# A change to a kernel

A Trainium2 kernel in raw Bass. Each change is traced through the code before it is run; then its result is given, and at the end why.

## The inputs

From the reference program:

~~~python
D_MODEL = 1024
BATCH = 1
SEQ = 128
DEPTH = 2
DEC_BATCH = 1
DEC_SEQ = 256
PAST_LEN = 128
GRID_W = 64
N_MIXERS = 2
N_DIFF = (DEPTH + 1) // 2
N_MLA = DEPTH // 2
N_MOD = 9
D_FF = 2816
DIFF_HEADS = 8
DIFF_HD = 64
DIFF_VD = 2 * DIFF_HD
MLA_HEADS = 16
MLA_NOPE = 64
MLA_ROPE = 32
MLA_QK = MLA_NOPE + MLA_ROPE
MLA_VD = 64
Q_RANK = 768
KV_RANK = 256
ROPE_THETA = 10000.0
EPS = 1e-6
Q_BLOCK = 128
DIFF_SCALE = DIFF_HD ** -0.5
MLA_SCALE = MLA_QK ** -0.5
kernel_name = "diffmla_macaron_adaln_prefix_step"
~~~

The reference program's inputs, by name, type and shape:

~~~text
x_prompt: float32 [1, 128, 1024]
x_sample: float32 [1, 256, 1024]
c: float32 [1, 1024]
cache_diff_k: float32 [1, 1, 128, 8, 2, 64]
cache_diff_v: float32 [1, 1, 128, 8, 128]
cache_mla_ckv: float32 [1, 1, 128, 256]
cache_mla_kpe: float32 [1, 1, 128, 32]
c_ctx: float32 [1024]
w_mod: float32 [2, 1024, 9216]
b_mod: float32 [2, 9216]
norm_g: float32 [2, 3, 1024]
ffn_w_in: float32 [2, 2, 1024, 5632]
ffn_w_out: float32 [2, 2, 2816, 1024]
diff_w_qkv: float32 [1, 1024, 3072]
diff_q_norm: float32 [1, 64]
diff_k_norm: float32 [1, 64]
diff_lambda: float32 [1, 4, 64]
diff_subln: float32 [1, 128]
diff_w_o: float32 [1, 1024, 1024]
mla_w_down: float32 [1, 1024, 1056]
mla_q_a_norm: float32 [1, 768]
mla_kv_a_norm: float32 [1, 256]
mla_w_q_up: float32 [1, 768, 1536]
mla_w_kv_up: float32 [1, 256, 2048]
mla_q_norm: float32 [1, 96]
mla_k_norm: float32 [1, 96]
mla_w_o: float32 [1, 1024, 1024]
~~~

## The kernel

This version passes the check below. Parts that the changes do not touch are left out, as marked.

~~~python
import math
from contextlib import ExitStack
import concourse.bass as bass
from concourse import mybir
import numpy as np
F32 = mybir.dt.float32
F32R = mybir.dt.float32r
ALU = mybir.AluOpType
ACT = mybir.ActivationFunctionType
AX = mybir.AxisListType
D = 1024
FF = 2816
P = 128
KD = D // P
KF = FF // P
T = 384
# ... lines 17 to 20 left out
NB = T // P
EPS = 1e-6
# ... lines 23 to 69 left out
def build_step(nc, d, o):
    ctx = ExitStack()
    with ctx:
        def sem(name):
            return ctx.enter_context(nc.semaphore(name))
# ... lines 75 to 92 left out
        sqacc = sb("sqacc", [P, T])
        square = sb("square", [P, T])
        wshift = sb("wshift", [P, 2, 4])
        var = sb("var", [P, NB])
        rstd = sb("rstd", [P, NB])
        std = sb("std", [P, NB])
# ... lines 99 to 103 left out
        ones = sb("ones", [P, P])
        ident = sb("ident", [P, P])
        epsc = sb("epsc", [P, 1])
        nhalf = sb("nhalf", [P, 8])
# ... lines 108 to 126 left out
        cond = sb("cond", [P, 2, D], where=early)
        ffn = ExitStack()
        wm = sb("wm", [P, WM_SLOTS, D], where=ffn)
        mod_prod = sb("mod_prod", [P, D], where=ffn)
# ... lines 131 to 141 left out
        with ExitStack() as part:
            v_all = sb("v_all", [P, 4, D], where=part)
            dqT = sb("dqT", [P, DIFF_HEADS, T], where=part)
            dkT = sb("dkT", [P, DIFF_HEADS, 4 * P], where=part)
            with ExitStack() as part2:
                qn = sb("qn", [P, NB, D], where=part2)
                kn = sb("kn", [P, 4, D], where=part2)
# ... lines 149 to 164 left out
        with ExitStack() as part:
            mv_all = sb("mv_all", [P, 4, D], where=part)
# ... lines 167 to 189 left out
        cn = mkT_flat[:, 0:NB * D].rearrange("p (b c) -> p b c", b=NB)
        cks = mkT_flat[:, NB * D:NB * (D + KV_RANK)].rearrange("p (b c) -> p b c", b=NB)
# ... lines 192 to 200 left out
        squares_all = wm[:].rearrange("p a b -> p (a b)")[:, 0:KD * T].rearrange("p (k t) -> p k t", k=KD)
# ... lines 202 to 205 left out
        ps = ctx.enter_context(nc.psum_tensor("ps", [P, 8, ROW], F32))
# ... lines 207 to 230 left out
        dve_consts = sem("dve_consts")
        cond_ready = sem("cond_ready")
        out_ready = sem("out_ready")
        x_squared = sem("x_squared")
        x_done = sem("x_done")
# ... lines 236 to 243 stand in the diff
        half_hi = sem("half_hi")
        half_lo = sem("half_lo")
        raw_used = sem("raw_used")
        blk_tmp = sem("blk_tmp")
# ... lines 248 to 250 left out
        bc_ready = sem("bc_ready")
        h_tmp = sem("h_tmp")
# ... lines 253 to 262 left out
        rb_ready = sem("rb_ready")
# ... lines 264 to 337 left out
                return arr[3 * i + (0 if i == 0 else -2):]
            return arr[i] if name in ("in", "out", "wo") else arr
        norms = [("in", 0), ("qkv", 0), ("in", 1), ("in", 2), ("down", 0), ("in", 3)]
        ffns = [("in", i) for i in range(4)]
# ... lines 342 to 348 stand in the diff
        HALF_NO = {n: i for i, n in enumerate((0, 1, 2, PHASE["out", 0][0] + 2 * KD + 1, PHASE["wo", 0][0] + 1,
                                               PHASE["wo", 0][0] + 3, PHASE["in", 1][0] + 3, PHASE["in", 2][0] + 3,
                                               PHASE["out", 2][0] + 2 * KD + 1, PHASE["wo", 1][0],
# ... lines 352 to 357 stand in the diff
                on_act = k % 2 == 0 if n in DEFER else n in PLAIN and k == 1
                CTX_COUNT[n, k] = (on_act, 1 + sum(1 for a, _ in CTX_COUNT.values() if a == on_act))
# ... lines 360 to 367 stand in the diff
            return (hx_hi, hx_lo) if n == 3 else (xg_hi, xg_lo)
        def xg_val(n, k):
            return KD * DEFER[n] + k + 1
        def temp(n, k):
# ... lines 372 to 426 left out
        def mla_pieces(u):
            return PIECES[(u // 2) % 2]
        def mla_exps(u):
            return 6 * (u // 4) + (2, 4, 5, 6)[u % 4]
# ... lines 431 to 437 stand in the diff
            return 16 * (q // WM_SLOTS + 1)
        block = ctx.enter_context(nc.Block())
        @block.sync
        def _(sp):
# ... lines 442 to 454 left out
            for k in range(KD):
# ... lines 456 to 458 left out
                elif k == 2:
# ... lines 460 to 462 left out
            sp.wait_ge(ss_ready, 1)
# ... lines 464 to 489 left out
        def _(pool):
            nc.gpsimd.memset(condT, 0.0).then_inc(condT_zero, 1)
            nc.gpsimd.memset(ident[:], 0.0).then_inc(pool_consts, 1)
            nc.gpsimd.memset(ones[:], 1.0).then_inc(pool_consts, 1)
            pool.wait_ge(pool_consts, 2)
# ... lines 495 to 502 stand in the diff
                                        ALU.pow).then_inc(orin_ready, 1)
                pool.wait_ge(orin_ready, h + 1)
                if h >= 2:
                    pool.wait_ge(oT_ready, h - 1)
# ... lines 507 to 510 left out
        def _(act):
            def high(n):
# ... lines 513 to 517 left out
                nc.scalar.activation(w_hi[:, slot, 0:width], w_raw[:, slot, 0:width], ACT.Copy).then_inc(w_hi_done, 1)
            def high_of(name, i, k):
                high(PHASE[name, i][0] + k)
            def high_half(n, half):
                slot = n % SLOTS
                act.wait_ge(w_loaded[slot], 16 * (n // SLOTS + 1))
                if n >= SLOTS:
                    act.wait_ge(panel_used, n - SLOTS + 1)
                cols = half_cols(n, half)
                nc.scalar.activation(w_hi[:, slot, cols], w_raw[:, slot, cols], ACT.Copy).then_inc(
# ... lines 528 to 534 stand in the diff
                act.wait_ge(h_tmp, lat_val(n, k))
                if n == 0:
                    act.wait_ge(gains, 2 * k + 2)
                nc.scalar.activation(temp(n, k)[:, LAT], temp(n, k)[:, LAT], ACT.Identity, bias=shift,
                                     scale=gm).then_inc(h_lat, 1)
            def contexts(n, k, gm, shift):
                act.wait_ge(h_tmp, lat_val(n, k))
                nc.scalar.activation(temp(n, k)[:, CTX], temp(n, k)[:, CTX], ACT.Identity, bias=shift,
                                     scale=gm).then_inc(h_ctx_act, 1)
            def h_high(n, k):
                act.wait_ge(h_lat, lat_val(n, k))
                act.wait_ge(*context_done(n, k))
                nc.scalar.activation(h_hi[:, k, :], temp(n, k), ACT.Copy).then_inc(h_hi_done, 1)
            def norm(n, layer, part):
                shift = 72 * layer + 24 * part
                i = PLAIN[n]
                root(n)
# ... lines 552 to 561 left out
                    h_high(n, k)
                    if k == (5 if n == 1 else KD - 1):
                        high_of(*norms[n], 2)
            def first_norm():
# ... lines 566 to 571 stand in the diff
                    elif k == KD // 2:
                        act.wait_ge(x_in, 16)
                    nc.scalar.activation(squares_all[:, k, :], x[:, k, :], ACT.Square).then_inc(x_squared, 1)
                def copied(k):
# ... lines 576 to 578 left out
                    nc.scalar.activation(rowm[:, k % 2, :], ps[:, rows_bank(k), 0:2 * P],
                                         ACT.Copy).then_inc(rows_copied, 1)
                def normed(k):
                    latents(0, k, gmul[:, k, 1:2], modc[:, k, 1:2])
# ... lines 583 to 593 stand in the diff
                h_high(0, 0)
                copied(2)
                h_high(0, 1)
                to_tile(2)
                h_high(0, 2)
                high_half(1, 0)
                high_half(1, 1)
                for k in range(3, KD):
# ... lines 602 to 607 stand in the diff
                act.wait_ge(shift_ready, 2 * DEFER[n] + 1)
                for s, seg in SEGS:
                    ins = nc.scalar.activation(xg_of(n)[0][:, k, seg], x[:, k, seg], ACT.Copy, scale=gmul[:, k, s:s + 1])
                ins.then_inc(xg_hi_done, 1)
            def late_norm(f, n, layer, part):
                shift = 72 * layer + 24 * part
                base = PHASE["in", f][0]
                root(n)
                high(base + 2)
                nc.scalar.activation(var[:], var[:], ACT.Silu)
                act.wait_ge(bc_ready, n + 1)
                nc.scalar.activation(sqacc[:], ps[:, 6, 0:T], ACT.Copy).then_inc(rb_ready, 1)
                for k in range(KD):
                    latents(n, k, gmul[:, k, 1:2], modc[:, shift + k, 1:2])
                    if k % 2 == 0:
                        contexts(n, k, gmul[:, k, 0:1], modc[:, shift + k, 0:1])
                    if n == 3:
# ... lines 625 to 631 left out
                for m in range(2):
                    act.wait_ge(scaled_out, 2 * DEFER[n] + m + 1)
                    for s, seg in SEGS:
                        ins = nc.scalar.activation(sg[:, m, seg], sg[:, m, seg], ACT.Silu, bias=wshift[:, m, s:s + 1])
                    ins.then_inc(silu_done, 1)
                for m in range(2):
                    act.wait_ge(prod_ready, KF * f + m + 1)
                    nc.scalar.activation(g_hi[:, m, :], prod[:, m, :], ACT.Copy).then_inc(g_hi_done, 1)
            def squares(rb, k):
                act.wait_ge(x_done, rb + k + 1)
                if k > 1:
                    act.wait_ge(sq_added, adds(rb // KD + 1, k - 1))
                nc.scalar.activation(square[:] if k else sqacc[:], x[:, k, :], ACT.Square).then_inc(x_squared, 1)
            def ffn_in(f, start=0):
                base = PHASE["in", f][0]
                for m in range(start, KF):
                    if m > 0:
                        high(base + m + 2)
                    act.wait_ge(panel_used, base + m + 1)
                    nc.scalar.activation(sg[:, m % 2, :], ps[:, bank_pair(m), 0:T], ACT.Silu).then_inc(silu_done, 1)
                    act.wait_ge(prod_ready, KF * f + m + 1)
                    nc.scalar.activation(g_hi[:, m, :], prod[:, m % 2, :], ACT.Copy).then_inc(g_hi_done, 1)
            def ffn_out(f, late=None):
                base = PHASE["out", f][0]
                if f < 3:
                    nc.scalar.activation(var[:], var[:], ACT.Sqrt)
                for j in range(2 * KD):
                    if base + j + 2 < PANELS and j < 2 * KD - 1:
                        high(base + j + 2)
                    if j == 2 * KD - 1 and f in (0, 2):
                        high_half(base + j + 2, 0)
                    if j % 2 and f < 3:
                        squares(RES_BASE["out", f], j // 2)
                        if late:
                            xg_high(late, j // 2)
                if f == 1:
                    high(base + 2 * KD + 1)
                elif f < 3:
                    high_half(base + 2 * KD + 1, 1)
            def wo(l, late):
                base = PHASE["wo", l][0]
                nc.scalar.activation(var[:], var[:], ACT.Sqrt)
                for j in range(4):
                    if 0 < j < 3 and (l or j == 2):
                        high(base + j + 2)
                    for k in (2 * j, 2 * j + 1):
                        if l == 0 and j == 1:
                            high_half(base + 3, k - 2)
                        squares(RES_BASE["wo", l], k)
# ... lines 681 to 683 left out
            def diff():
# ... lines 685 to 701 left out
                def head_roots(c):
                    act.wait_ge(red_done, c + 1)
                    nc.scalar.activation(rms[:, 0:24], ssq[:, 0:24], ACT.Sqrt, bias=epsc[:, 0:1],
                                         scale=1.0 / DIFF_HD).then_inc(rms_done, 1)
                def evac_turn(i):
                    act.wait_ge(tr_ready, i + 1)
                    nc.scalar.activation(ddst(TURN_SEQ[i]), ps[:, 6 + i % 2, :].rearrange("p (h t) -> p h t", h=4),
                                         ACT.Copy).then_inc(tr_done, 1)
                def values_of(half, blk, bank):
                    nc.scalar.activation(v_all[:, 1 + blk, half * ROW:(half + 1) * ROW], ps[:, bank, :],
                                         ACT.Copy).then_inc(v_done, 1)
                def evac_aT(u):
# ... lines 714 to 717 left out
                    nc.scalar.activation(aT[:, u % 2, 0:n], ps[:, 6, 0:n], ACT.Copy).then_inc(at_done, 1)
# ... lines 719 to 723 left out
                def out_head(h):
                    act.wait_ge(oT_ready, h + 1)
                    nc.scalar.activation(wo_from(0, h)[0], ps[:, 6, 0:T], ACT.Copy,
                                         scale=subg[:, 0:1]).then_inc(oT_hi, 1)
                act.wait_ge(dve_consts, 1)
# ... lines 729 to 761 left out
                for u in range(U + 3):
                    if u == 0:
                        high_of("wo", 0, 0)
                    elif u == 2:
                        act.wait_ge(v_block, 1)
                        values_of(1, 0, V_BANK[0])
                    elif u == 6:
                        high_half(PHASE["wo", 0][0] + 1, 0)
                        high_half(PHASE["wo", 0][0] + 1, 1)
                    elif u == 8:
# ... lines 772 to 788 left out
            def mla():
                def rounded(j):
                    act.wait_ge(cT_ready, j + 1)
                    act.wait_ge(panel_used, PHASE["down", 0][0] + (5 if j < 4 else 6))
                    if j >= 6:
                        nc.scalar.activation(ckvo[:, j - 6, :], ps[:, C_BANK[j], CTX], ACT.Copy,
                                             scale=gdown[:, j:j + 1]).then_inc(ckv_out, 1)
                    nc.scalar.activation(h_hi[:, j, :], ps[:, C_BANK[j], 0:T], ACT.Copy,
# ... lines 797 to 803 left out
                def q_roots(c):
# ... lines 805 to 807 left out
                    for b in range(NB):
                        ins = nc.scalar.activation(rms[:, 4 * b:4 * b + 4], ssq[:, 4 * b:4 * b + 4], ACT.Sqrt,
# ... lines 810 to 821 left out
                def key_roots(half):
                    act.wait_ge(mred_done, 5 + half)
                    nc.scalar.activation(rms[:, 0:32], ssq[:, 0:32], ACT.Sqrt, bias=epsc[:, 0:1],
                                         scale=1.0 / QK).then_inc(mrms_done, 1)
                def values(half, slot):
# ... lines 827 to 830 left out
                    nc.scalar.activation(mv_all[:, slot, half * ROW:(half + 1) * ROW], ps[:, V_BANKS[half][slot], :],
                                         ACT.Copy).then_inc(mv_done, 1)
                def evac(t):
                    act.wait_ge(mtr_ready, TURN_COUNT[t])
                    src = ps[0:QK, TURN_BANK[t], :].rearrange("p (h t) -> p h t", h=4)
                    if t < 12:
                        nc.scalar.activation(mdst(t), src, ACT.Copy).then_inc(mtr_act, 1)
                    else:
                        act.wait_ge(kgain_ready, 1)
                        nc.scalar.activation(mdst(t), src, ACT.Copy, scale=kgain[:, 0:1]).then_inc(mtr_act, 1)
# ... lines 841 to 843 left out
                nc.scalar.activation(cn[:, :, 0:DOWN], ps[:, 0:3, 0:DOWN], ACT.Copy).then_inc(cn_done, 1)
# ... lines 845 to 847 left out
                nc.scalar.activation(cn[:, :, DOWN:2 * DOWN], ps[:, 3:6, 0:DOWN], ACT.Copy).then_inc(cn_done, 1)
# ... lines 849 to 853 left out
                nc.scalar.activation(cn[:, 2, 2 * DOWN:D], ps[:, 2, 0:D - 2 * DOWN], ACT.Copy).then_inc(cn_done, 1)
                nc.scalar.activation(cn[:, 0:2, 2 * DOWN:D], ps[:, 6:8, 0:D - 2 * DOWN], ACT.Copy).then_inc(cn_done, 1)
# ... lines 856 to 861 left out
                nc.scalar.activation(kvstd[:], dss[:, :, 2], ACT.Sqrt, bias=epsc[:, 0:1],
# ... lines 863 to 922 left out
                def evac_aT(u):
# ... lines 924 to 927 left out
                    nc.scalar.activation(maT[:, u % 4, 0:n], ps[:, 4 + u % 2, 0:n], ACT.Copy).then_inc(mat_done, 1)
# ... lines 929 to 945 left out
            nc.scalar.activation(cond[:], cond[:], ACT.Silu).then_inc(cond_ready, 1)
# ... lines 947 to 975 left out
        def _(v):
            nc.vector.memset(hn[:, 0, :], 0.0).then_inc(zeros_ready, 1)
            nc.vector.memset(epsc[:], EPS).then_inc(dve_consts, 1)
            nc.vector.memset(nhalf[:], -0.5).then_inc(dve_consts, 1)
# ... lines 980 to 987 left out
            def low_half(n, half):
                slot = n % SLOTS
                cols = half_cols(n, half)
                if half:
                    v.wait_ge(w_hi_done, n + 1)
                else:
                    v.wait_ge(half_hi, HALF_NO[n] + 1)
                nc.vector.tensor_tensor(w_lo[:, slot, cols], w_raw[:, slot, cols],
                                        w_hi[:, slot, cols].bitcast(F32), ALU.subtract).then_inc(
                                            w_lo_done if half else half_lo, 1)
# ... lines 998 to 1016 left out
            def one_plus_scale(layer, part, ks):
                scale = 72 * layer + 24 * part + 8
                gain(nc.vector.scalar_tensor_tensor(gmul[:, ks], modc[:, scale + ks.start:scale + ks.stop, :], 1.0,
                                                    norm_g[:, 3 * layer + part, ks], ALU.add, ALU.mult))
            def norm_gains(layer, part):
                shift = 72 * layer + 24 * part
                v.wait_ge(mod_step, 2 * (shift + 16 - FIRST_MODS))
                gain(nc.vector.tensor_tensor(modc[:, shift:shift + 16, :], modc[:, shift:shift + 16, :],
                                             bmod[:, shift:shift + 16, :], ALU.add))
                one_plus_scale(layer, part, slice(0, KD))
            def residual_gains(layer, part, factor):
                gate = 72 * layer + 24 * part + 16
                v.wait_ge(mod_step, 2 * (gate + 8 - FIRST_MODS))
# ... lines 1030 to 1049 stand in the diff
                nc.vector.tensor_scalar(temp(n, k)[:, CTX], temp(n, k)[:, CTX], gmul[:, k, 0:1],
                                        modc[:, shift + k, 0:1], ALU.mult, ALU.add).then_inc(h_ctx, 1)
            def h_low(n, k):
                v.wait_ge(h_hi_done, lat_val(n, k))
                nc.vector.tensor_tensor(h_lo[:, k, :], temp(n, k), h_hi[:, k, :].bitcast(F32),
                                        ALU.subtract).then_inc(h_lo_done, 1)
            def first_norm():
# ... lines 1057 to 1074 stand in the diff
                low_half(0, 0)
                scaled(0, 0)
                context(0, 0, 0)
                scaled(0, 1)
                low_half(0, 1)
                gains_of(1)
                context(0, 1, 0)
                scaled(0, 2)
                h_low(0, 0)
                scaled(0, 3)
                gains_of(2)
# ... lines 1086 to 1088 left out
                low_half(1, 0)
                low_half(1, 1)
                for k in range(3, KD):
                    gains_of(k)
                    context(0, k, 0)
                    if k + 1 < KD:
                        if k - 3 < RAW:
                            v.wait_ge(raw_used, k - 2)
                        scaled(0, k + 1)
                    h_low(0, k)
                low_half(2, 0)
                low_half(2, 1)
            def norm(n, layer, part):
                shift = 72 * layer + 24 * part
                i = PLAIN[n]
                def rows(b):
                    return slice(b * P, (b + 1) * P)
                def block_scaled(b):
                    if b == 0:
                        v.wait_ge(bc_first, i + 1)
                    else:
                        v.wait_ge(bc_ready, n + 1)
                    src = ps[:, 3, 0:P] if b == 0 else ps[:, 6, rows(b)]
                    nc.vector.tensor_tensor(temp(n, 0)[:, rows(b)], x[:, 0, rows(b)], src, ALU.mult).then_inc(blk_tmp, 1)
                def block_full(b):
                    c = 1 if b < 2 else 0
                    v.wait_ge(blk_tmp, NB * i + b + 1)
                    nc.vector.tensor_scalar(temp(n, 3)[:, rows(b)], temp(n, 0)[:, rows(b)], gmul[:, 0, c:c + 1],
                                            modc[:, shift, c:c + 1], ALU.mult, ALU.add).then_inc(blk_full, 1)
# ... lines 1118 to 1122 left out
                reciprocal(n)
# ... lines 1124 to 1128 left out
                scaled(n, 1)
# ... lines 1130 to 1133 left out
                for k in range(2, KD):
                    scaled(n, k)
                    h_low(n, k - 1)
                    context(n, k, shift)
                    if k == 3:
                        low_half(PHASE[norms[n]][0] + 1, 1)
# ... lines 1140 to 1158 left out
            def scale_out(f, n, m):
# ... lines 1160 to 1163 left out
                nc.vector.tensor_tensor(sg[:, m, :], ps[:, bank, 0:T], sqacc[:], ALU.mult)
                nc.vector.tensor_tensor(prod[:, m, :], ps[:, bank + 1, 0:T], sqacc[:], ALU.mult).then_inc(scaled_out, 1)
            def late_norm(f, n, layer, part):
# ... lines 1167 to 1169 left out
                for k in range(KD):
                    scaled(n, k)
# ... lines 1172 to 1177 left out
                    elif k == 5:
                        low_half(base + 3, 0)
                h_low(n, KD - 1)
                low_half(base + 3, 1)
                scale_out(f, n, 1)
                for m in range(2):
                    v.wait_ge(silu_done, KF * f + m + 1)
                    for s, seg in SEGS:
                        ins = nc.vector.scalar_tensor_tensor(prod[:, m, seg], prod[:, m, seg],
                                                             wshift[:, m, 2 + s:3 + s], sg[:, m, seg],
                                                             ALU.add, ALU.mult)
# ... lines 1189 to 1193 left out
            def add_square(rb, k):
                v.wait_ge(x_squared, KD + rb + k + 1)
                if k > 1:
                    v.wait_ge(sq_added, adds(rb // KD + 1, k - 1))
                nc.vector.tensor_tensor(sqacc[:], sqacc[:], square[:], ALU.add).then_inc(sq_added, 1)
            def update(k, bank, final=False):
                for s, seg in reversed(SEGS):
                    ins = nc.vector.scalar_tensor_tensor(x[:, k, seg], ps[:, bank, seg], gres[:, k, s:s + 1],
                                                         x[:, k, seg], ALU.mult, ALU.add)
# ... lines 1203 to 1222 left out
            def ffn_out(f, layer, part, after, late=None):
# ... lines 1224 to 1243 left out
                if late:
                    add_square(rb, KD - 1)
                    xg_low(late, KD - 1)
                    reciprocal(late)
                    low(base + 2 * KD + 1)
                elif after:
                    low_half(base + 2 * KD + 1, 0)
            def wo(l, after, late):
# ... lines 1252 to 1255 left out
                if l == 0:
# ... lines 1257 to 1265 left out
                    low_half(base + 3, 0)
                    add_square(rb, 2)
                    xg_low(late, 2)
                    low_half(base + 3, 1)
# ... lines 1270 to 1285 left out
                reciprocal(late)
# ... lines 1287 to 1292 left out
            def rope(X, groups, half, off, blk):
# ... lines 1294 to 1305 left out
                step(nc.vector.tensor_tensor(X, a1, b1, ALU.add))
            def diff():
                step(nc.vector.tensor_scalar(gq[:, 0, :], gq[:, 0, :], DIFF_SCALE, None, ALU.mult))
                step(nc.vector.tensor_scalar(subg[:], subg[:], 1.0 - LAM_INIT, None, ALU.mult))
                for c in range(4):
# ... lines 1311 to 1314 left out
                    nc.vector.tensor_reduce(ssq[:, 0:24].rearrange("p (b g) -> p b g", b=NB),
                                            sq3[:].rearrange("p b (g e) -> p b g e", g=8), AX.X,
                                            ALU.add).then_inc(red_done, 1)
                    v.wait_ge(rms_done, c + 1)
                    step(nc.vector.reciprocal(rinv[:, 0:24], rms[:, 0:24]))
# ... lines 1320 to 1341 left out
                step(nc.vector.tensor_scalar(neglam[:, 0:1], neglam[:, 1:2], -LAM_INIT, None, ALU.add))
# ... lines 1343 to 1350 left out
                def mix(u):
                    n = len(pieces(u))
                    v.wait_ge(exp_done, exps_upto(u, 2))
                    step(nc.vector.reciprocal(ri[:, u % 3, 0:n], sums(u, 1)))
# ... lines 1355 to 1358 left out
                    for j, (qb, at, slots) in enumerate(pieces(u)):
                        cols = slice(at, at + len(slots) * P)
                        ins = nc.vector.scalar_tensor_tensor(a[:, u % 2, cols], e[:, u % 3, 1, cols],
                                                             ri2[:, u % 3, j:j + 1], e[:, u % 3, 0, cols], ALU.mult,
                                                             ALU.add)
# ... lines 1364 to 1372 left out
                def out_variance(h):
                    step(nc.vector.scalar_tensor_tensor(esq[:, h % 2, :], drs[:, h % 4, 0, :], EPS, drs[:, h % 4, 0, :], ALU.mult,
                                                        ALU.mult))
                    v.wait_ge(osq_done, 3 * h + 3)
                    nc.vector.scalar_tensor_tensor(ovar[:, h % 2, :], oss[:, h % 2, :], 1.0 / DIFF_VD, esq[:, h % 2, :], ALU.mult,
                                                   ALU.add).then_inc(ovar_ready, 1)
# ... lines 1379 to 1387 left out
                for u in range(U + 3):
# ... lines 1389 to 1394 left out
                    if u == 8:
                        low_half(PHASE["wo", 0][0] + 1, 0)
                    elif u == 13:
                        low_half(PHASE["wo", 0][0] + 1, 1)
# ... lines 1399 to 1404 left out
                    elif u == 15:
# ... lines 1406 to 1408 left out
            def square_latent(n):
                lo, hi = ((0, DOWN), (DOWN, Q_RANK), (Q_RANK, D))[n]
# ... lines 1411 to 1419 left out
            def rope_heads(t4):
# ... lines 1421 to 1433 left out
                return nc.vector.tensor_tensor(X, a1, b1, ALU.add)
            def mla():
# ... lines 1436 to 1448 left out
                def q_sums(c):
                    v.wait_ge(msq_done, c + 1)
                    nc.vector.tensor_reduce(ssq[:, 0:12].rearrange("p (b g) -> p b g", b=NB),
                                            msq3[:, :, 0:T].rearrange("p b (g e) -> p b g e", g=4), AX.X,
                                            ALU.add).then_inc(mred_done, 1)
                def q_scaled(c):
                    b0 = 3 * (c % 2)
                    v.wait_ge(mrms_done, c + 1)
                    step(nc.vector.reciprocal(rinv[:, 0:12], rms[:, 0:12]))
# ... lines 1458 to 1470 left out
                def key_sums(half):
                    v.wait_ge(msq_done, 5 + half)
                    step(nc.vector.tensor_reduce(ssq[:, 0:32].rearrange("p (b g) -> p b g", b=4),
                                                 msq4.rearrange("p b (g e) -> p b g e", g=8), AX.X, ALU.add))
                    s4 = ssq[:, 0:32].rearrange("p (b g) -> p b g", b=4)
                    nc.vector.tensor_tensor(s4, s4, kpss[:].unsqueeze(2).to_broadcast([P, 4, 8]),
                                            ALU.add).then_inc(mred_done, 1)
                def key_inverse(half):
                    v.wait_ge(mrms_done, 5 + half)
                    step(nc.vector.reciprocal(rinv[:, 0:32], rms[:, 0:32]))
# ... lines 1481 to 1508 left out
                nc.vector.tensor_copy(kpe[:, 3, :], ps[:, 2, D - 2 * DOWN:DOWN]).then_inc(kpe_ready, 1)
                v.wait_ge(cn_done, 4)
                nc.vector.tensor_copy(kpe[:, 1:3, :], ps[:, 6:8, D - 2 * DOWN:DOWN]).then_inc(kpe_ready, 1)
                square_latent(1)
                square_latent(2)
                step(nc.vector.tensor_tensor(dtot[:], dss[:, :, 0], dss[:, :, 1], ALU.add))
                nc.vector.tensor_scalar(qeps[:], dtot[:], EPS / Q_RANK, EPS * EPS, ALU.mult,
                                        ALU.add).then_inc(qeps_ready, 1)
# ... lines 1517 to 1520 left out
                step(nc.vector.reciprocal(kvr[:], kvstd[:]))
                nc.vector.tensor_tensor(cks, cn[:, :, Q_RANK:D], kvr[:].unsqueeze(2).to_broadcast([P, NB, KV_RANK]),
# ... lines 1523 to 1537 left out
                step(nc.vector.tensor_reduce(kpss[:], kps[:], AX.X, ALU.add))
# ... lines 1539 to 1573 left out
                def scale(u):
                    n = len(mla_pieces(u))
                    v.wait_ge(mexp_done, mla_exps(u))
                    step(nc.vector.reciprocal(ri[:, u % 4, 0:n], rs[:, u % 4, 0:n]))
# ... lines 1578 to 1588 left out
                for u in range(U + 6):
# ... lines 1590 to 1595 left out
                    elif u == 3:
                        low_half(PHASE["wo", 1][0], 0)
                    elif u == 9:
                        low_half(PHASE["wo", 1][0], 1)
# ... lines 1600 to 1618 left out
            nc.vector.tensor_reduce(lams[:], lamt, AX.X, ALU.add).then_inc(lam_step, 1)
# ... lines 1620 to 1636 left out
        def _(pe):
            def mm3(out, l_hi, l_lo, r_hi, r_lo, first, last):
                nc.tensor.matmul(out, l_hi, r_hi, start=first, stop=False)
                nc.tensor.matmul(out, l_hi, r_lo, start=False, stop=False)
# ... lines 1641 to 1653 stand in the diff
                    pe.wait_ge(x_squared, KD * (n + 1))
                    for b in range(NB):
                        mm = nc.tensor.matmul(ps[:, 4 + b, T:T + 1], square[:, b * P:(b + 1) * P], ones[:, 0:1],
# ... lines 1657 to 1666 stand in the diff
                for b in range(NB):
                    mm = nc.tensor.matmul(ps[:, 6, b * P:(b + 1) * P], rstd[:, b:b + 1].to_broadcast([P, P]),
                                          ident[:], start=True, stop=True)
                mm.then_inc(bc_ready, 1)
            def fill(count):
                for _ in range(count):
                    nc.tensor.matmul(ps[:, 2, 0:P], ident[:], ones[:], start=True, stop=True)
# ... lines 1674 to 1677 left out
            def norm(n):
                pe.wait_ge(small_in, 32)
                sum_squares(n)
                warm(1)
                fill(1)
                broadcast(n)
# ... lines 1684 to 1686 left out
            def ffn_in(f, n):
# ... lines 1688 to 1699 left out
                if n in DEFER:
                    pe.wait_ge(w_lo_done, base + 1)
                    for k in range(KD):
                        pe.wait_ge(xg_lo_done, xg_val(n, k))
                        mm = early(0, k)
                        if k == SUMS_AFTER[n]:
                            sum_squares(n)
                        elif k == SUMS_AFTER[n] + 1:
                            broadcast(n)
# ... lines 1709 to 1715 left out
                else:
                    def mod_rows(k):
# ... lines 1718 to 1721 left out
                            for g in range(4):
                                mm = nc.tensor.matmul(ps[32 * g:32 * g + 32, rows_bank(k), 0:2 * P],
                                                      condT[:, 4 * i + g, :], wm_first[:, k, 4 * i + g, :],
                                                      start=i == 0, stop=i == 1)
# ... lines 1726 to 1737 stand in the diff
                        if half == 0:
                            pe.wait_ge(h_lat, lat_val(n, k))
                            pe.wait_ge(*context_done(n, k))
                            if k == 0:
# ... lines 1742 to 1756 left out
                                 h_lo[:, k, :], False, k == KD - 1)
                        if half and k == KD - 1:
                            mm.then_inc(panel_used, 1)
                    def zeros(count):
# ... lines 1761 to 1774 stand in the diff
                    mod_columns(1)
                    plain(0, 0, 1)
                    mod_rows(2)
                    plain(0, 1, 0)
# ... lines 1779 to 1815 left out
                for m in range(2, KF):
# ... lines 1817 to 1819 left out
                    elif m >= 3:
# ... lines 1821 to 1875 left out
            def project(n, kh, per, width, hk, banks, first, last, waits=None, fresh=None, beside=None):
                for kk in range(per):
# ... lines 1878 to 1882 left out
                    for blk in range(NB):
                        out, cols = ps[:, banks[blk], 0:width], slice(blk * P, (blk + 1) * P)
                        if fresh is not None and k == 0:
                            at = NB * PLAIN[fresh] + blk + 1
# ... lines 1887 to 1901 left out
            def turn_heads(t):
# ... lines 1903 to 1905 left out
                elif t not in (6, 10):
# ... lines 1907 to 1917 left out
            def diff():
# ... lines 1919 to 1929 left out
                def scores(u):
# ... lines 1931 to 1934 left out
                    elif u == 1:
# ... lines 1936 to 1979 left out
                def value_part(i):
                    blk, kh = V_PARTS[i // 2]
                    n = base + 10 + kh
                    if i % 2 == 0:
# ... lines 1984 to 1986 left out
                        elif blk == 2 and kh == 0:
# ... lines 1988 to 1995 left out
                    elif i in (5, 9):
# ... lines 1997 to 2012 left out
                for u in range(U):
# ... lines 2014 to 2018 left out
                    elif u == 14:
                        out_part(1, 0)
                    elif u == 15:
# ... lines 2022 to 2027 left out
                    elif u == 8:
                        out_part(0, 0)
                    elif u == 10:
                        out_part(0, 1)
                    elif u == 12:
                        out_part(0, 2)
                    elif u == 14:
                        out_part(1, 1)
                    elif u == 15:
# ... lines 2037 to 2052 left out
            def mla():
# ... lines 2054 to 2242 left out
                for u in range(U):
# ... lines 2244 to 2247 left out
                    elif u == 8:
# ... lines 2249 to 2277 left out
def rope_table():
    out = np.zeros((2, 2, P, 64 + ROPE), np.float32)
# ... lines 2280 to 2292 left out
def kernel(x_prompt, x_sample, c, cache_diff_k, cache_diff_v, cache_mla_ckv, cache_mla_kpe, c_ctx,
# ... lines 2294 to 2304 left out
    both = np.stack([A(diff_w_o)[0], A(mla_w_o)[0]])
    arrays = {
        "xT": tokens.reshape(T, KD, P).transpose(2, 1, 0),
        "cond": every(np.stack([A(c_ctx), A(c)[0]]), 2, D),
        "b_mod": np.broadcast_to(A(b_mod).reshape(DEPTH * 72, P).T[:, :, None], (P, DEPTH * 72, 2)),
        "norm_g": np.broadcast_to(A(norm_g).reshape(6, KD, P).transpose(2, 0, 1)[..., None], (P, 6, KD, 2)),
        "condT": np.stack([A(c_ctx).reshape(D), A(c)[0].reshape(D)]).reshape(2, KD, P).transpose(2, 1, 0),
        "w_mod_first": A(w_mod)[0][:, 0:2 * D].reshape(KD, P, 2, KD, P).transpose(3, 1, 0, 2, 4).reshape(KD, P, KD, 2 * P),
        "w_mod": A(w_mod).reshape(DEPTH, D, 72, P).transpose(0, 2, 3, 1).reshape(MODS, P, D)[FIRST_MODS:],
# ... lines 2314 to 2329 left out
        "cache_k": A(cache_diff_k)[0, 0].reshape(P, D),
        "cache_v": A(cache_diff_v)[0, 0].reshape(P, D),
# ... lines 2332 to 2335 left out
    outs = {"yT": (KD, P, T), "new_k": (P, D), "new_v": (P, D), "new_ckvT": (2, P, P), "new_kpe": (P, ROPE)}
# ... lines 2337 to 2342 left out
    y = r["yT"].reshape(D, T).T
# ... lines 2344 to 2346 left out
~~~

## The check

Each version is built for the chip and then run in the instruction-level simulator with its race detector on. The run must end, and the outputs must be finite and agree with the reference within bounds. A version can fail by a data race, a semaphore race, a deadlock, NaN or inf, wrong values, a read of memory that it has not written, or a refusal by the build. The simulator fills memory that was never written with NaN and refuses most reads of bytes that still belong to an earlier tile.

## Change 1, to the kernel above

~~~diff
--- before.py
+++ after.py
@@ -236,8 +236,6 @@
         sq_added = sem("sq_added")
         mod_step = sem("mod_step")
         ss_ready = sem("ss_ready")
-        var_ready = sem("var_ready")
-        rstd_ready = sem("rstd_ready")
         std_ready = sem("std_ready")
         root_ready = sem("root_ready")
         bc_first = sem("bc_first")
@@ -342,7 +340,7 @@
         residuals = [("out", 0), ("wo", 0), ("out", 1), ("out", 2), ("wo", 1), ("out", 3)]
         DEFER = {2: 0, 3: 1, 5: 2}
         SUMS_AFTER = {2: 3, 3: 2, 5: 2}
-        ROOT_COPY = {0: 1, 2: 2, 3: 3, 5: 4}
+        ROOT_COPY = {2: 1, 3: 2, 5: 3}
         PLAIN = {1: 0, 4: 1}
         HALF = 1024
         RAW = 2
@@ -352,6 +350,8 @@
                                                PHASE["in", 3][0] + 3))}
         def half_cols(n, half):
             return slice(HALF * half + (RAW * P if n < 2 else 0), min(HALF * half + HALF, PANEL[n][2]))
+        SUM_BANK = {0: 5, 1: 4, 4: 4}
+        SUMS_LATE = 2
         CTX_COUNT = {}
         for n in range(6):
             for k in range(1 if n in PLAIN else 0, KD):
@@ -360,8 +360,8 @@
         def context_done(n, k):
             on_act, count = CTX_COUNT[n, k]
             return (h_ctx_act if on_act else h_ctx), count
-        def first_bank(k):
-            return 6 if k % 2 else 2
+        def first_cols(k, s):
+            return ps[:, 2, 4 * (k % 2) + 2 * s:4 * (k % 2) + 2 * s + 2]
         def rows_bank(k):
             return 3 if k % 2 else 7
         def xg_of(n):
@@ -431,7 +431,7 @@
         def lat_val(n, k):
             return KD * n + k + 1 - sum(1 for p in PLAIN if p <= n)
         def adds(n, k):
-            return KD - 1 + sum(KD - 2 if p in PLAIN else KD - 1 for p in range(1, n)) + k
+            return KD - 1 - SUMS_LATE + sum(KD - 2 if p in PLAIN else KD - 1 for p in range(1, n)) + k
         def h_val(n, k):
             return lat_val(n, k)
         def wm_loads(q):
@@ -495,8 +495,6 @@
             nc.gpsimd.affine_select(out=ident[:], in_=ident[:], compare_op=ALU.not_equal, fill=1.0, base=0,
                                     pattern=[[-1, P]], channel_multiplier=1).then_inc(pool_consts, 1)
             pool.wait_ge(dve_consts, 2)
-            pool.wait_ge(var_ready, 1)
-            nc.gpsimd.tensor_tensor(rstd[:], var[:], nhalf[:, 0:NB], ALU.pow).then_inc(rstd_ready, 1)
             for h in range(DIFF_HEADS):
                 pool.wait_ge(ovar_ready, h + 1)
                 nc.gpsimd.tensor_tensor(orin[:, h % 2, :], ovar[:, h % 2, :], nhalf[:, 0:NB],
@@ -528,7 +526,7 @@
                     w_hi_done if half else half_hi, 1)
             def root(n):
                 act.wait_ge(ss_ready, n + 1)
-                ss = ps[:, 4:4 + NB, T] if n in PLAIN else ps[:, 6, T:T + NB]
+                ss = ps[:, SUM_BANK[n]:SUM_BANK[n] + NB, T] if n in SUM_BANK else ps[:, 6, T:T + NB]
                 nc.scalar.activation(std[:], ss, ACT.Sqrt, bias=epsc[:, 0:1],
                                      scale=1.0 / D).then_inc(std_ready, 1)
             def latents(n, k, gm, shift):
@@ -566,6 +564,8 @@
                 act.wait_ge(condT_in, 16)
                 act.wait_ge(condT_zero, 1)
                 nc.scalar.activation(condT[:, :, 0:2], cond_raw, ACT.Silu).then_inc(condT_ready, 1)
+                act.wait_ge(dve_consts, 1)
+                nc.scalar.activation(std[:, 0:1], epsc[:, 0:1], ACT.Sqrt)
                 for k in range(KD):
                     if k == 0:
                         act.wait_ge(x_half_in, 16)
@@ -583,11 +583,10 @@
                     h_high(0, k)
                 def to_tile(k):
                     latents(0, k, gmul[:, k, 1:2], modc[:, k, 1:2])
+                root(0)
                 copied(0)
                 high_half(0, 0)
                 high_half(0, 1)
-                act.wait_ge(bc_ready, 1)
-                nc.scalar.activation(sqacc[:], ps[:, 6, 0:T], ACT.Copy).then_inc(rb_ready, 1)
                 to_tile(0)
                 copied(1)
                 to_tile(1)
@@ -602,6 +601,7 @@
                     copied(k)
                     to_tile(k)
                     h_high(0, k)
+                nc.scalar.activation(var[:], var[:], ACT.Silu)
                 high_half(2, 0)
                 high_half(2, 1)
             def xg_high(n, k):
@@ -1030,20 +1030,19 @@
                 gain(nc.vector.tensor_tensor(modc[:, gate:gate + 8, :], modc[:, gate:gate + 8, :],
                                              bmod[:, gate:gate + 8, :], ALU.add))
                 gain(nc.vector.tensor_scalar(gres[:], modc[:, gate:gate + 8, :], factor, None, ALU.mult))
-            def invert(n):
-                v.wait_ge(ss_ready, n + 1)
-                nc.vector.tensor_scalar(var[:], ps[:, 6, T:T + NB], 1.0 / D, EPS, ALU.mult, ALU.add).then_inc(var_ready, 1)
             def reciprocal(n):
-                v.wait_ge(std_ready, n)
+                v.wait_ge(std_ready, n + 1)
                 nc.vector.reciprocal(rstd[:], std[:]).then_inc(root_ready, 1)
             def scaled(n, k):
                 if n in ROOT_COPY:
                     if k == 0:
                         v.wait_ge(rb_ready, ROOT_COPY[n])
-                    elif n and k >= 3:
+                    elif k >= 3:
                         v.wait_ge(h_lo_done, h_val(n, k - 3))
                     nc.vector.tensor_tensor(temp(n, k), x[:, k, :], sqacc[:], ALU.mult).then_inc(h_tmp, 1)
                     return
+                if n == 0 and k == 0:
+                    v.wait_ge(bc_ready, 1)
                 nc.vector.tensor_tensor(temp(n, k), x[:, k, :], ps[:, 6, 0:T], ALU.mult).then_inc(h_tmp, 1)
             def context(n, k, shift):
                 v.wait_ge(h_tmp, lat_val(n, k))
@@ -1057,18 +1056,18 @@
                 v.wait_ge(pool_consts, 3)
                 nc.vector.tensor_reduce(pick, ident[:].rearrange("p (g c) -> p c g", g=4)[:, 0:2, :], AX.X,
                                         ALU.add).then_inc(pick_ready, 1)
-                for k in range(1, KD):
+                for k in range(1, KD - SUMS_LATE):
                     v.wait_ge(x_squared, k + 1)
                     if k > 1:
                         v.wait_ge(sq_added, k - 1)
                     nc.vector.tensor_tensor(sqacc[:], squares_all[:, 0, :] if k == 1 else sqacc[:],
                                             squares_all[:, k, :], ALU.add).then_inc(sq_added, 1)
                 v.wait_ge(small_in, 32)
-                invert(0)
+                reciprocal(0)
                 def gains_of(k):
                     v.wait_ge(first_mods, k + 1)
                     gain(nc.vector.tensor_tensor(modc[:, k:k + KD + 1:KD, :],
-                                                 ps[:, first_bank(k), 0:4].rearrange("p (s c) -> p s c", s=2),
+                                                 ps[:, 2, 4 * (k % 2):4 * (k % 2) + 4].rearrange("p (s c) -> p s c", s=2),
                                                  bmod[:, k:k + KD + 1:KD, :], ALU.add))
                     one_plus_scale(0, 0, slice(k, k + 1))
                 gains_of(0)
@@ -1641,13 +1640,18 @@
                 return nc.tensor.matmul(out, l_lo, r_hi, start=False, stop=last)
             def sum_squares(n):
                 if n == 0:
-                    pe.wait_ge(sq_added, KD - 1)
+                    for k in range(KD - SUMS_LATE, KD):
+                        pe.wait_ge(x_squared, k + 1)
+                        for b in range(NB):
+                            nc.tensor.matmul(ps[:, SUM_BANK[0] + b, T:T + 1], squares_all[:, k, b * P:(b + 1) * P],
+                                             ones[:, 0:1], start=k == KD - SUMS_LATE, stop=False)
+                    pe.wait_ge(sq_added, KD - 1 - SUMS_LATE)
                 else:
                     pe.wait_ge(sq_added, adds(n, KD - 2 if n in PLAIN else KD - 1))
                 for b in range(NB):
-                    col = T + (0 if n in PLAIN else b)
-                    out = ps[:, 4 + b if n in PLAIN else 6, col:col + 1]
-                    mm = nc.tensor.matmul(out, sqacc[:, b * P:(b + 1) * P], ones[:, 0:1], start=True, stop=n not in PLAIN)
+                    out = ps[:, SUM_BANK[n] + b, T:T + 1] if n in SUM_BANK else ps[:, 6, T + b:T + b + 1]
+                    mm = nc.tensor.matmul(out, sqacc[:, b * P:(b + 1) * P], ones[:, 0:1], start=n != 0,
+                                          stop=n not in PLAIN)
                 if n in PLAIN:
                     warm(1)
                     fill(1)
@@ -1657,10 +1661,7 @@
                                               start=False, stop=True)
                 mm.then_inc(ss_ready, 1)
             def broadcast(n):
-                if n == 0:
-                    pe.wait_ge(rstd_ready, 1)
-                else:
-                    pe.wait_ge(root_ready, n)
+                pe.wait_ge(root_ready, n + 1)
                 if n in PLAIN:
                     nc.tensor.matmul(ps[:, 3, 0:P], rstd[:, 0:1].to_broadcast([P, P]), ident[:], start=True,
                                      stop=True).then_inc(bc_first, 1)
@@ -1726,12 +1727,10 @@
                         mm.then_inc(rows_ready, 1)
                     def mod_columns(k):
                         pe.wait_ge(rows_copied, k + 1)
-                        if k == 1:
-                            pe.wait_ge(rb_ready, ROOT_COPY[0])
-                        elif k >= 2:
+                        if k >= 2:
                             pe.wait_ge(gains, 2 * k - 3)
                         for s in range(2):
-                            mm = nc.tensor.matmul(ps[:, first_bank(k), 2 * s:2 * s + 2],
+                            mm = nc.tensor.matmul(first_cols(k, s),
                                                   rowm[:, k % 2, s * P:(s + 1) * P], pick, start=True, stop=True)
                         mm.then_inc(first_mods, 1)
                     def plain(m, k, half):
@@ -1761,14 +1760,13 @@
                         for _ in range(count):
                             nc.tensor.matmul(ps[:, 4, 0:T], hn[:, 0, 0:P], hn[:, 0, :], start=True, stop=True)
                     pe.wait_ge(zeros_ready, 1)
-                    zeros(9)
+                    zeros(8)
                     pe.wait_ge(condT_ready, 1)
                     pe.wait_ge(pick_ready, 1)
+                    sum_squares(0)
                     mod_rows(0)
-                    sum_squares(0)
+                    broadcast(0)
                     mod_columns(0)
-                    zeros(1)
-                    broadcast(0)
                     zeros(1)
                     mod_rows(1)
                     plain(0, 0, 0)
~~~

### Trace

1. The diff, hunk by hunk.
   - Semaphores `var_ready` and `rstd_ready` go. `ROOT_COPY` drops key 0 and renumbers the rest to 1, 2, 3.
   - `SUM_BANK = {0: 5, 1: 4, 4: 4}` and `SUMS_LATE = 2` are new.
   - `first_bank` (banks 6/2) becomes `first_cols`: bank 2, columns 0:4 or 4:8. `adds` loses 2.
   - Pool loses its pow on `var` into `rstd`.
   - ACT: `root` indexes `SUM_BANK`. A dummy Sqrt runs from `epsc` into `std[:, 0:1]`. `root(0)` is added before `copied(0)`. The bank 6 to `sqacc` copy goes. A Silu of `var` onto itself is added.
   - DVE: `invert` goes. `reciprocal` waits for `std_ready` n+1. `scaled(0, 0)` waits for `bc_ready` and reads bank 6. The adds stop at k=5, and `gains_of` reads bank 2.
   - PE: squares 6 and 7 are summed by matmul into banks 5, 6, 7 at column T. `broadcast` waits for `root_ready` n+1. The order is now `sum_squares(0)`, `mod_rows(0)`, `broadcast(0)`, `mod_columns(0)`.

2. Counts. `sq_added` in the first norm gets 5 increments (k=1..5), and PE waits for `KD - 1 - SUMS_LATE` = 5. For n=1, `adds(1, 6)` = 5+0+6 = 11. That is 5 plus the 6 adds that a PLAIN norm waits for, where the old value was 13. `x_squared` still reaches 8. `rb_ready` keeps copies only for n=2, 3, 5, with waits 1, 2, 3. `std_ready` and `root_ready` gain one increment at n=0, and both waits move to n+1. All of these balance.

3. Does the three-matmul sum accumulate correctly? For bank 5+b, k=6 has `start=True`, k=7 has `start=False`, and the `sqacc` matmul has `start=n != 0`, which is False, with stop True. Each block has its own bank, so one start does not clear another group's bits. The printed lines put no other matmul in these banks between. All eight squares are counted once: 0..5 in `sqacc`, 6 and 7 directly. The value is right.

4. Is there a cycle in the new order?
   - ACT finishes all squares, then waits in `root(0)` for `ss_ready` 1. PE needs `x_squared` 8 and `sq_added` 5, and both come earlier.
   - PE's `mod_rows(0)` feeds `copied(0)`. `broadcast(0)` needs `root_ready` 1, which DVE gives after `std_ready` 1.
   - `mod_columns(0)` needs `rows_copied` 1, which ACT gives after `root(0)`. DVE's `gains_of(0)` then gets `first_mods` 1.
   - `low_half(0, 0)` needs `high_half(0, 0)`, which ACT issues after `copied(0)`.

   No cycle appears.

5. Bank 2 now holds both parities. Can `mod_columns(1)` write it while `gains_of(0)` reads it? Its own gains wait starts at k=2 and covers only k-2. It also waits for `rows_copied` 2, from `copied(1)`. ACT issues that after `to_tile(0)`, whose `latents` has `act.wait_ge(gains, 2 * k + 2)`, that is 2. So the reads of `gains_of(0)` are complete. In the middle, `copied(4)` follows `to_tile(3)`, which waits for gains 8. The last, `copied(7)`, follows `to_tile(6)`, which waits for 14. That wait orders bank 2 fully.

6. Bank 6 is now read by DVE in every `scaled(0, k)`. Old `mod_columns` for odd k wrote bank 6, and the new one does not. `mod_rows` uses 7 and 3, and `zeros` uses 4. `broadcast(0)` writes bank 6 after `root_ready` 1, hence after ACT's read of it. The banks of `plain` stand in left-out lines, so nothing is claimed of them.

7. `root(0)` reads `ps[:, 5:8, T]`, which is banks 5, 6 and 7 on all 128 partitions, once `ss_ready` reaches 1. What does PE do after that increment? It goes to `mod_rows(0)`, and `rows_bank(0)` is 7. The matmuls write `ps[32 * g:32 * g + 32, 7, 0:256]` for g=0..3, so all four quadrants of bank 7 are written. The bytes differ from column 384, but bank and quadrants are the same.

8. Does anything order that read before those writes? `root(0)` itself signals `std_ready` and, through DVE, `root_ready`. PE first waits for `root_ready` in `broadcast(0)`, after `mod_rows(0)`. Lines 1718 to 1721 inside `mod_rows` are left out but unchanged. In the passing kernel `mod_rows(0)` ran before `sum_squares(0)` and no printed first-norm line called `root(0)`, so a wait there on this root's result would have stalled it. The pair is unordered. The Trainium skill's PSUM page says a TensorE write and a ScalarE read in one bank and quadrant at once raise PSUM_COLLISION even at disjoint columns, and that guarding goes by bank and quadrant, not by address.

9. Did the old order have this? Sums lay in bank 6 columns T..T+2, DVE's `invert` read bank 6, and PE meanwhile touched banks 2 and 4. `broadcast` then waited for `rstd_ready`. The exposure is new, made by moving `mod_rows(0)` behind the sum and spreading the sum over 5..7.

10. The dummy Sqrt reads `epsc` after `dve_consts` 1, the first increment of `dve_consts` in the in-order DVE stream, which belongs to the `epsc` memset. `std[:, 0:1]` is rewritten by `root(0)` on the same engine, before DVE reads it behind `std_ready`. The SBUF and PSUM operands of these ACT instructions are legal.

11. Who writes `var` before the new Silu on `var`? Formerly `invert(0)` did, and it is removed. No printed line now writes `var` except ACT's in-place dummies, which read it first. A writer in a left-out line cannot be excluded. Without one, this reads unwritten NaN bytes. The result feeds only later dummies. It comes at the end of `first_norm`, well after step 8.

12. `temp` reuse for n=0: `scaled` no longer applies `wait_ge(h_lo_done, ...)` at k>=3, since 0 left `ROOT_COPY`. Each `scaled(0, k+1)` now comes before `h_low(0, k)` in program order and after `h_low(0, k-1)`, which is the same DVE queue. Since `temp` rotates in left-out lines, slot reuse is not decided here. The `raw_used` waits at k=3 and 4 remain.

13. Weighing: the earliest fault is the unordered bank 7 pair, PE `mod_rows(0)` against ACT `root(0)`, present on every schedule as a missing order. Second is the unwritten `var`, a never-written read if no hidden line fills it. Values and counts otherwise hold. The forecast is a data race, a PSUM bank conflict in bank 7.

Verdict before the run: it fails with a data race (chance of passing: 12 in 100).

### Result

The version failed with a data race.

~~~text
PsumBankConflict: PSUM bank conflict (core 0): Activation READ(ps) and the earlier PE WRITE(ps) both use PSUM bank 7, partitions 0-31, and nothing orders them: the earlier instruction is PE instruction #22 and engine Activation is only synchronized with PE instructions through #17.
Prior Instruction I-5944 :  PE Matmult out=[dt.float32@ps_set+3584:[[4096, 32], [1, 256]]] in=[dt.float32@wm_first_set+1024:[[16384, 128], [1, 256]], dt.float32@mod_prod_set+640:[[1024, 128], [1, 32]]] start_tensor_calc=False stop_tensor_calc=True tile_size=(128, 32) tile_position=(0, 0) 
Current Instruction I-775 : ACT Activation wait:S[ss_ready]>=1 out=[dt.float32@std_set:[[3, 128], [1, 3]]] in=[dt.float32@ps_set+2944:[[4096, 128], [512, 3]], dt.float32@epsc_set:[[1, 128], [1, 1]], 0.0009765625, 0] func=ActivationFunctionType.Sqrt  update:S[std_ready]++1
~~~

## Trying a fix

Steps 7 and 8: PE #22 is a `mod_rows(0)` write to bank 7, and Activation is ordered through #17, the last sum. Starting the sums at bank 4 avoids bank 7 and keeps the new order. Step 11's `var` gets a written source, `std`.

~~~diff
--- before.py
+++ after.py
@@ -351,5 +351,5 @@
         def half_cols(n, half):
             return slice(HALF * half + (RAW * P if n < 2 else 0), min(HALF * half + HALF, PANEL[n][2]))
-        SUM_BANK = {0: 5, 1: 4, 4: 4}
+        SUM_BANK = {0: 4, 1: 4, 4: 4}
         SUMS_LATE = 2
         CTX_COUNT = {}
@@ -602,5 +602,5 @@
                     to_tile(k)
                     h_high(0, k)
-                nc.scalar.activation(var[:], var[:], ACT.Silu)
+                nc.scalar.activation(var[:], std[:], ACT.Silu)
                 high_half(2, 0)
                 high_half(2, 1)
~~~

The sums then use banks 4, 5 and 6. `zeros(8)` precedes them on PE; `broadcast(0)`, which writes bank 6, waits for `root_ready` 1, and the next `zeros(1)` in bank 4 follows it. `mod_rows(0)` keeps bank 7. `root(0)` fills all of `std` before the last Silu reads it, so later dummies get written, positive values. No count changes. The remaining risk is a left-out use of bank 6 or of a renumbered semaphore, and it is small. Chance of passing: 86 in 100.

The patched version passed the check.

The run confirms that sums in banks 4, 5 and 6 close the conflict with `mod_rows(0)`; the patched version was not run on a chip. The patch cures the fault without an added wait and gives up no part of the change. The `var` edit was not run alone, so the pass does not prove that it was needed: a writer of `var` in left-out lines stays possible.

## Why change 1 failed

The Trainium skill's PSUM page guards by bank and 32-partition quadrant, so disjoint columns give no protection, and a colliding read may return wrong data: a chip is exposed too. Before the change `mod_rows(0)` preceded the sums, which lay in bank 6, and PE wrote only banks 2 and 4 between the sums and the `rstd_ready` wait.

The trace in hindsight. The forecast before the run was right, and steps 7 and 8 decided it. Step 12 is false twice. "`scaled` no longer applies `wait_ge(h_lo_done, ...)` at k>=3" for n=0: the earlier line was `elif n and k >= 3`, so n=0 never had that wait. "Each `scaled(0, k+1)` now comes ... after `h_low(0, k-1)`": `scaled(0, 3)` is issued right after `h_low(0, 0)`, with no `h_low(0, 1)` printed before it. Step 8 rested partly on left-out lines of `mod_rows`; the message settles that they give no order. Step 11's unwritten `var` is left open: the message reports only the bank conflict, and the patched version, which passed, gives the Silu `std` as its source.

To carry over. When a PSUM result moves to other banks or other matmuls move behind it, compare every bank and quadrant the reader touches with the next PE writes, up to the wait by which PE learns the read is done; disjoint columns do not help.
